# A change to a kernel

A Trainium2 kernel in raw Bass. Each change is traced through the code before it is run; then its result is given, and at the end why.

## The inputs

From the reference program:

~~~python
D_MODEL = 1024
BATCH = 1
SEQ = 512
DEPTH = 1
DEC_BATCH = 8
DEC_SEQ = 1
PAST_LEN = 256
PAGE_SIZE = 128
N_META = 16
MIX_WIDTH = D_MODEL
H_M = 4
D_V_M = MIX_WIDTH // 2 // H_M
D_QK_M = D_V_M // 2
H_DA = 4
D_V_DA = MIX_WIDTH // 2 // H_DA
D_QK_DA = D_V_DA // 2
CHUNK = 128
Q_BLOCK = 128
N_GROUPS = 4
EXPERTS_PER_GROUP = 8
N_EXPERTS = N_GROUPS * EXPERTS_PER_GROUP
TOP_K_IN_GROUP = 2
D_EXPERT = D_MODEL // 4
EPS = 1e-6
FORGET_BIAS = 3.0
PROJ_SIZES = (H_M * D_QK_M, H_M * D_QK_M, H_M * D_V_M, H_M * D_V_M, H_M, H_M,
              H_DA * 2 * D_QK_DA, H_DA * 2 * D_QK_DA, H_DA * D_V_DA)
PROJ_WIDTH = sum(PROJ_SIZES)
kernel_name = 'hymba_mlstm_diffattn_hmoe_step'
~~~

The reference program's inputs, by name, type and shape:

~~~text
x_prompt: float32 [1, 512, 1024]
x_sample: float32 [8, 1, 1024]
cache_k: float32 [1, 20, 128, 4, 128]
cache_v: float32 [1, 20, 128, 4, 128]
state_C: float32 [1, 8, 4, 128, 64]
state_n: float32 [1, 8, 4, 64]
state_m: float32 [1, 8, 4]
page_table: int32 [8, 2]
meta_tokens: float32 [16, 1024]
norm_mix: float32 [1, 1024]
w_in: float32 [1, 1024, 3080]
b_gates: float32 [1, 8]
head_norm_m: float32 [1, 128]
lambda_q1: float32 [1, 64]
lambda_k1: float32 [1, 64]
lambda_q2: float32 [1, 64]
lambda_k2: float32 [1, 64]
head_norm_da: float32 [1, 128]
w_out: float32 [1, 1024, 1024]
norm_ffn: float32 [1, 1024]
w_group: float32 [1, 1024, 4]
b_group: float32 [1, 4]
w_router: float32 [1, 1024, 32]
b_router: float32 [1, 32]
w_gate_e: float32 [1, 32, 1024, 256]
w_up_e: float32 [1, 32, 1024, 256]
w_down_e: float32 [1, 32, 256, 1024]
norm_final: float32 [1024]
~~~

## The kernel

This version passes the check below. Parts that the changes do not touch are left out, as marked.

~~~python
import math
from contextlib import ExitStack
import concourse.bass as bass
from concourse import mybir
D = 1024
SEQ = 512
NMETA = 16
NDEC = 8
PAST = 256
PAGE = 128
NPAGES = PAST // PAGE
NPOOL = 20
H = 4
DQ = 64
DV = 128
# ... lines 16 to 19 left out
KC = D // 128
# ... lines 21 to 53 left out
W_COLS = dict(mqk=0, mv=512, mo=1024, gates=1536, dq=1544, dk=2056, dv=2568)
BLOCKS = ["dv", "dq", "dk", "mqk", "mv", "mo", "wo0", "wo1"]
PROJ = BLOCKS[:6]
FEATURE = ("dq", "dk", "mqk")
UNITS = [(j, h) for j in (4, 0, 1, 2, 3) for h in range(H)]
def nrows(j):
    return 128 if j < NT else N4
# ... lines 61 to 67 stand in the diff
    def block(b):
        items = [("acc", b, m) for m in range(4)] + [("small", b)]
        if b != "dv" and b != "mo":
            items += [("ft", b)]
        if b == "dk":
# ... lines 73 to 77 left out
    order += block("dq") + [("gates",)]
    for m in range(4):
        order += [dk[m], ("decscore", 2 * m), ("decscore", 2 * m + 1)] + ([("rowexp",)] if m == 1 else [])
    mqk, mv, mo = block("mqk"), block("mv"), block("mo")
    halves = lambda items: [part for i in items for part in ([("pre",) + i[1:], i] if i[0] == "acc" else [i])]
# ... lines 83 to 86 left out
    order += dk[4:5] + a[:1] + dk[5:] + [("rows",)]
# ... lines 88 to 92 left out
    for u, work in zip(UNITS, beside):
        if prev:
            order.append(("tp",) + prev)
        order.append(("qk",) + u)
        if summed is not None:
            order.append(("ona", summed))
        order += work
        if normed is not None:
            order.append(("oa", normed))
        normed, summed = summed, None
        if prev:
            order.append(("pv",) + prev)
            whole += [prev[0]] if prev[1] == H - 1 else []
        if ("decsel",) in order and whole and u != UNITS[-1]:
            summed = whole.pop(0)
            order.append(("hsa", summed))
        prev = u
    order += [("oa", normed)] if normed is not None else []
    inner = tuple(i[1] for i in order if i[0] == "hsa")
# ... lines 112 to 117 left out
    order += [("decay", 0)] + more() + [("tp",) + prev, ("mqk_s", 0)] + more() + [("pv",) + prev] + norm("hsa")
    order += [("decay", 1), ("mpa", 0)] + gate() + more() + [("mqk_s", 1)] + norm("ona") + more() + [("mpb", 0), ("decay", 2)]
    order += norm("oa") + gate() + more() + [("mpa", 1)] + gate() + more() + [("mqk_s", 2)] + gate() + more()
    order += [("mpb", 1), ("decay", 3), ("mdec1",)] + more() + [("mpa", 2)] + gate() + more() + [("mqk_s", 3), ("wsk",)] + more()
    order += [("mpb", 2)] + gate() + more() + [("mpa", 3)] + more() + [("mpb", 3)] + more()
    order += [("hs", 0), ("hs", 1), ("on", 0)] + more() + [("hs", 2), ("on", 1), ("mdec2",), ("ot", 0)] + gate()
    for j in range(NTILES):
        order += [(k, j + d) for k, d in (("hs", 3), ("on", 2), ("ot", 1)) if j + d < NTILES]
        norm = [("rt", j - 1), ("xn", j - 1)] if j else []
        order += norm + [("wo", j, 0)] if j == T4 else [("wo", j, 0)] + norm
        order += [("wo", j, 1)] if j < T4 else []
        order += (gate() if j < 2 else []) + (gate() if j < 1 else [])
        order += [("logit", j - 1)] if j else []
        order += [("mdec3",)] if j == 2 else []
    assert not list(fill) and not list(sig)
    order += [("rt", T4), ("xn", T4), ("logit", T4), ("cfin", 0), ("rank",), ("cfin", 1), ("invert",), ("order",), ("weights",)]
    order += [("cfin", 2)]
# ... lines 135 to 140 left out
def banks_of(item):
    kind = item[0]
    if kind == "xt":
        return ("Sa",) if item[1] % 2 == 0 else ("Sb",)
    if kind == "acc":
        return ("a%d" % (item[2] % 2),)
    if kind in ("wo", "wa"):
        return ("a%d" % item[2],)
    if kind == "small":
        return (small_bank(item[1]),)
    if kind == "tp":
        return ("t", "m") if item[1] < NT else ("m",)
    if kind == "tok":
        return ("pt"[item[2] % 2],)
    if kind == "cfin":
        return ("Sa",) if item[1] == 2 else ()
    if kind == "rt":
        return ("Sb" if item[1] < T4 else "Sa",)
    return {"ot": ("Sa",), "gates": ("t", "p"), "ft": ("p",),
            "rct": ("t",), "decsm": ("t",), "dect": ("p",), "decmix": ("t",), "decmix2": ("p",), "decsel": ("t",), "qk": ("Sa", "Sb"), "pv": ("p",),
            "mqk_s": ("Sa", "Sb"), "mpa": ("t",), "mpb": ("p",), "oa": ("t",), "mdec2": ("t",),
            "logit": ("t",), "rank": ("p",), "invert": ("t",)}.get(kind, ())
def fillings():
    count, nth = {}, {}
    for item in ORDER:
# ... lines 166 to 181 left out
def build(nc, x_prompt, x_sample, cache_k, cache_v, state_C, state_n, state_m, page_table, meta_tokens,
# ... lines 183 to 189 left out
    with ctx:
        def sb(name, shape, dt=f32):
            return ctx.enter_context(nc.sbuf_tensor(name, shape, dt))
        def sem(name):
            return ctx.enter_context(nc.semaphore(name))
        def dram(name, shape):
            return nc.dram_tensor(name, shape, f32, kind="Internal").ap()
        tok_rows = dram("tok_rows", (TOK, D))
        x_rows = dram("x_rows", (TOK, D))
        out_rows, end_rows = dram("out_rows", (2 * SECOND, D)), dram("end_rows", (2 * SECOND, D))
# ... lines 200 to 205 left out
        XHT = sb("XHT", [128, 2 * NTILES * D + KC * TOK])
        X = XHT[:, 0:NTILES * D].rearrange("p (j d) -> p j d", d=D)
        HO = XHT[:, NTILES * D:2 * NTILES * D].rearrange("p (j d) -> p j d", d=D)
        hT = XHT[:, 2 * NTILES * D:].rearrange("p (k t) -> p k t", t=TOK)
# ... lines 210 to 212 left out
        MVA = sb("MVA", [128, NTILES, H, DV + 1])
        MO = sb("MO", [128, NTILES, H * DV])
        MK = sb("MK", [128, NTILES, H * DQ])
        ident, ones, tri = sb("ident", [128, 128]), sb("ones", [128, 128]), sb("tri", [128, 128])
        maskneg = sb("maskneg", [128, 128])
        gm, gda = sb("gm", [128, DV]), sb("gda", [128, DV])
        gmix, gffn = sb("gmix", [128, KC]), sb("gffn", [128, KC])
        wr = sb("wr", [128, KC, NGRP + NEXP])
        wg = sb("wg", [128, KC, 36])
# ... lines 222 to 226 left out
        ss, rr = sb("ss", [128, 16]), sb("rr", [128, 16])
        ss8, rr8 = sb("ss8", [128, NTILES, 8]), sb("rr8", [128, NTILES, 8])
        RC = sb("RC", [128, NTILES, 68])
# ... lines 230 to 251 left out
        Wd = sb("Wd", [128, NPAGES, 32])
        dcol = sb("dcol", [64, 8])
        padT = sb("padT", [128, H, N4])
        qk64 = sb("qk64", [64, 2, DQ])
        dr = sb("dr", [N4, 64])
        dqT = FT[:, 0:4 * TOK].rearrange("p (m t) -> p m t", t=TOK)
# ... lines 258 to 264 stand in the diff
        GB = SC[:, 0:H * TOK].rearrange("p (h t) -> p h t", t=TOK)
        WTs = [(SC[:, o:o + 1280], SC[0:NMETA, o + 1280:o + 1280 + TOK]) for o in (2208, 4040)]
        P2 = [SC[:, o:o + 2 * 528].rearrange("p (m s) -> p m s", m=2) for o in (2208, 4040)]
        AT = SC[:, 5096:5096 + 640].rearrange("p (b t) -> p b t", t=128)
        R = SC[:, 4040:4040 + TOK]
        junk = SC[:, 0:D]
        hoflat = HO[:, 3:5, :].rearrange("p a b -> p (a b)")
# ... lines 272 to 277 left out
        gfin = MK[:, :, :].rearrange("p a b -> p (a b)")[:, 0:D]
        kring = [MO[:, n, :] for n in range(5)]
        qring = [MVA[:, n, :, :].rearrange("p h d -> p (h d)")[:, 0:512] for n in range(NTILES)] + [kring[4]]
        vring = kring[:4] + [HO[:, n, 0:512] for n in range(4)]
# ... lines 282 to 284 left out
        sqd, junk2 = dvflat[:, 0:D], dvflat[:, D:2 * D]
        bank = [ctx.enter_context(nc.psum_tensor("bank%d" % n, [128, 512], f32)) for n in (0, 1)]
        Sps = ctx.enter_context(nc.psum_tensor("scores", [128, 2, 1024], f32))
        pt_, pp_ = (ctx.enter_context(nc.psum_tensor(n, [128, 512], f32)) for n in ("bank_t", "bank_p"))
        PS = {"a0": bank[0], "a1": bank[1], "t": pt_, "p": pp_, "m": Sps[:, 1, 896:1024]}
        filled = {b: sem("filled_" + b) for b in ("a0", "a1", "Sa", "Sb", "t", "p", "m")}
        freed = {b: sem("freed_" + b) for b in ("a0", "a1", "Sa", "Sb", "t", "p", "m")}
        x_in = [sem("x_in%d" % j) for j in range(NTILES)]
        wg_in = sem("wg_in")
        const_in, const_made, pad_zeroed = sem("const_in"), sem("const_made"), sem("pad_zeroed")
        gmix_in, ident_made, dr_zeroed, wg_zeroed = sem("gmix_in"), sem("ident_made"), sem("dr_zeroed"), sem("wg_zeroed")
        gfin_in = sem("gfin_in")
        block_in = [sem("block_in%d" % s) for s in range(3)]
        block_used = sem("block_used")
        squares = sem("squares")
        rsq = sem("rsq")
        sums_ready = sem("sums_ready")
        hn_ready = sem("hn_ready")
        act_step, dve_step, pool_step = (sem(n) for n in ("act_step", "dve_step", "pool_step"))
# ... lines 304 to 353 left out
        Wdn = [e[:, 4096:6144].rearrange("p (f n) -> p f n", n=D) for e in eslot]
        XG = [DVt[:, 0:2, :].rearrange("p a b -> p (a b)"), DVt[:, 2:4, :].rearrange("p a b -> p (a b)")]
        mvflat = MVA[:, :, :, :].rearrange("p a b c -> p (a b c)")
        YO = [mvflat[:, 0:D], mvflat[:, D:2 * D]]
        hflat = XHT[:, 2 * NTILES * D:]
# ... lines 359 to 361 left out
        aT = [a.rearrange("p (f t) -> p f t", t=128)
              for a in (FT[:, 6144:6400], MK[:, :, :].rearrange("p a b -> p (a b)")[:, D:D + 256])]
# ... lines 364 to 415 left out
        YG = [WS[:, 3 * D * j:3 * D * j + 2 * D].rearrange("p (c d) -> p c d", c=2) for j in range(NT)]
        XE = [WS[:, 3 * D * j + 2 * D:3 * D * (j + 1)] for j in range(NT)] + [moflat[:, 2052:2116]]
# ... lines 418 to 424 left out
        def before(eng, item, b):
            if NTH[item, b]:
                eng.wait_ge(freed[b.rstrip("2")], NTH[item, b])
        def after(eng, item, b):
            eng.wait_ge(filled[b.rstrip("2")], NTH[item, b] + 1)
        def drained(eng, item, b):
            eng.wait_ge(freed[b.rstrip("2")], NTH[item, b] + 1)
        def late_bank(j, half):
            if j >= 2:
                return Sps[:, j - 2, 512 * half:512 * half + 512]
# ... lines 435 to 440 stand in the diff
        def count(kind, *rest):
            n = 0
            for item in ORDER:
                if item[0] == kind:
                    n += 1
                    if item[1:] == rest:
# ... lines 447 to 459 left out
        UIDX = {u: n for n, u in enumerate(UNITS)}
        block = ctx.enter_context(nc.Block())
        @block.sync
        def _(sp):
            small = [(gffn[:, :], norm_ffn[0].rearrange("(p k) -> p k", k=KC)),
                     (bgi[:, :], b_gates[0, 0:H].rearrange("(h a) -> h a", a=1)),
                     (bgf[:, :], b_gates[0, H:2 * H].rearrange("(h a) -> h a", a=1)),
                     (wr[:, :, 0:NGRP], w_group[0].rearrange("(p k) n -> p k n", k=KC)),
                     (wr[:, :, NGRP:], w_router[0].rearrange("(p k) n -> p k n", k=KC)),
# ... lines 469 to 476 left out
            def load_x(j):
                sp.dma_start(X[:, j, :], x_prompt[0, 128 * j:128 * (j + 1), :]).then_inc(x_in[j], 16)
            def load_block(n):
                b = BLOCKS[n]
                if n >= 3:
                    sp.wait_ge(block_used, n - 2)
# ... lines 483 to 489 stand in the diff
                sp.dma_start(Wgu[w][:, 1], w_up_e[0, e].rearrange("(p k) n -> p k n", k=KC)).then_inc(up_in[w // 2], 16)
            def down(w, e):
                sp.dma_start(Wdn[w], w_down_e[0, e].rearrange("(p f) n -> p f n", f=FC)).then_inc(dn_in[w // 2], 16)
            for j in range(2):
                load_x(j)
            load_block(0)
            for j in range(2, NT):
                load_x(j)
            sp.wait_ge(pad_zeroed, 1)
            sp.dma_start(X[0:NMETA, T4, :], meta_tokens).then_inc(x_in[T4], 16)
            sp.dma_start(X[S0:N4, T4, :], x_sample[:, 0, :]).then_inc(x_in[T4], 16)
            load_block(1)
            sp.wait_ge(dr_zeroed, 1)
            assert len(small) == NCONST
            for dst, src in small:
                sp.dma_start(dst, src, allow_slow_non_contiguous=True).then_inc(const_in, 16)
            load_block(2)
            for item in ORDER:
                kind = item[0]
                if kind == "small" and PROJ.index(item[1]) + 3 < len(BLOCKS):
                    load_block(PROJ.index(item[1]) + 3)
                if kind == "small":
# ... lines 512 to 527 left out
                    elif item[1] == "dv":
# ... lines 529 to 590 left out
                elif last_half(item):
# ... lines 592 to 595 left out
                    sp.dma_start(x_rows[128 * j:128 * j + nrows(j)], X[0:nrows(j), j, :]).then_inc(x_out, 16)
                    if j == 2:
                        drained(sp, ("rt", 1), "Sb")
                        gate(4, 4)
                    elif j == T4:
                        drained(sp, ("rt", 3), "Sb")
                        up(4, 4)
                elif kind == "xn":
# ... lines 604 to 607 left out
                    sp.dma_start(tok_rows[128 * j:128 * j + nrows(j)], HO[0:nrows(j), j, :]).then_inc(xrow_out, 16)
# ... lines 609 to 663 left out
            def further_pair(i):
                ids = [sp.value_load(TE[0:1, bass.DynSlice(2 * i + u, 1)], min_val=0, max_val=NEXP - 1) for u in range(2)]
                second = more - (2 * i + 1)
                def both(load, signal):
# ... lines 668 to 670 left out
                    with sp.If(second < 1):
                        sp.nop().then_inc(signal[0], 16)
# ... lines 673 to 705 left out
        def _(pool):
            steps = [0]
            def link(ins):
                steps[0] += 1
                ins.then_inc(pool_step, 1)
                pool.wait_ge(pool_step, steps[0])
            pool.dma_start(pages[:, :], page_table.rearrange("b p -> (b p)").partition_broadcast(128)).then_inc(ptab_in, 16)
            link(pool.memset(dr[:, :], 0.0))
            pool.nop().then_inc(dr_zeroed, 1)
            link(pool.memset(ident[:, :], 0.0))
            link(pool.affine_select(out=ident[:, :], in_=ident[:, :], compare_op=ALU.not_equal, fill=1.0,
                                    base=0, pattern=[[-1, 128]], channel_multiplier=1))
            pool.nop().then_inc(ident_made, 1)
            link(pool.memset(neghalf[:, :], -0.5))
            roots = [0]
            def decode_masks():
                for m, o in ((mask1, 0), (mask2, 16)):
                    link(pool.memset(m[:, :], 0.0))
                    for g in range(4):
                        link(pool.affine_select(out=m[:, :], in_=m[:, :], compare_op=ALU.not_equal, fill=1.0,
                                                base=-(36 * g + o), pattern=[[-1, H]], channel_multiplier=1))
# ... lines 727 to 731 left out
                pool.nop().then_inc(sel_made, 1)
            def rsqrt(dst, src, width, wait_sem, wait_val):
                pool.wait_ge(wait_sem, wait_val)
                link(pool.tensor_scalar(dst, src, 1.0 / width, EPS, ALU.mult, ALU.add))
# ... lines 736 to 739 left out
            for j in range(NTILES):
                n = nrows(j)
                rsqrt(rr[0:n, j:j + 1], ss[0:n, j:j + 1], D, squares, j + 1)
# ... lines 743 to 767 left out
            pool.nop().then_inc(const_made, 1)
# ... lines 769 to 789 left out
            for item in ORDER:
                kind = item[0]
                if kind == "decay":
# ... lines 793 to 802 left out
                    if h == H - 1:
                        pool.wait_ge(mixed, len(UNITS))
                        link(pool.memset(maskneg[:, :], 0.0))
                        pool.nop().then_inc(sel_made, 1)
# ... lines 807 to 834 left out
            def few_masks():
# ... lines 836 to 842 left out
                pool.nop().then_inc(sel_made, 1)
# ... lines 844 to 854 left out
                pool.nop().then_inc(sel_made, 1)
# ... lines 856 to 892 left out
            pool.nop().then_inc(all_out, 1)
            for k, j in enumerate(LASTLY):
                rsqrt(rr[:, 10 + j:11 + j], ss[:, (15 if j == T4 else 10 + j):][:, 0:1], D, fsq, k + 1 + (k >= LASTLY.index(T4)))
        @block.scalar
        def _(act):
            steps = [0]
            def link(ins):
                steps[0] += 1
                ins.then_inc(act_step, 1)
                act.wait_ge(act_step, steps[0])
            act.dma_start(gmix[:, :], norm_mix[0].rearrange("(p k) -> p k", k=KC)).then_inc(gmix_in, 16)
            act.wait_ge(ident_made, 1)
            link(act.activation(lam[:, 5:6], ident[:, 0:1], ACT.Square))
            for j in range(NTILES):
                n = nrows(j)
                act.wait_ge(x_in[j], 16 if j < NT else 32)
                if j:
                    act.wait_ge(squares, j)
                act.activation(junk[0:n, :], X[0:n, j, :], ACT.Square, accum_out=ss[0:n, j:j + 1]).then_inc(squares, 1)
            def copy(dst, src, scale=1.0):
                return act.activation(dst, src, ACT.Copy, scale=scale)
            for item in ORDER:
                kind = item[0]
                if kind == "gates":
# ... lines 917 to 929 left out
                    link(act.activation(rE[:, :], rE[:, :], ACT.Exp, scale=-1.0))
                    act.activation(rE[:, :], rE[:, :], ACT.Ln, bias=1.0).then_inc(rows_ln, 1)
                elif kind == "acc":
                    b, m = item[1:]
                    if (b, m) == ("dq", 1):
                        g = w_in[0].rearrange("(p k) n -> p k n", k=KC)[:, :, W_COLS["gates"]:W_COLS["gates"] + 8]
                        act.wait_ge(wg_zeroed, 1)
# ... lines 937 to 939 left out
                    src = PS["a%d" % (m % 2)]
                    if b in FEATURE:
                        scale = DQ ** -0.5 if b == "dq" or (b == "mqk" and m >= 2) else 1.0
                        ins = copy(feat[b][:, m, 0:512], src[:, :], scale)
                    elif b == "dv":
                        ins = copy(DVt[:, m, :], src[:, :])
                    elif b == "mv":
                        if m == 0:
                            act.wait_ge(page_used, len(DEC))
                        ins = copy(MVA[:, m, :, 0:DV], src[:, :].rearrange("p (h d) -> p h d", d=DV))
                    else:
                        if m == 0:
                            after(act, ("decsel",), "t")
                        ins = act.activation(MO[:, m, :], src[:, :], ACT.Exp, scale=-1.0)
                    ins.then_inc(freed["a%d" % (m % 2)], 1)
                elif kind == "small":
# ... lines 956 to 958 left out
                    for u in range(2):
                        src = PS[r][64 * u:64 * u + N4, 0:256]
                        cols = slice(256 * u, 256 * u + 256)
                        if b == "dq":
                            ins = copy(tokst[0][0:N4, cols], src, DQ ** -0.5)
                        elif b == "dk":
                            ins = copy(tokst[1][0:N4, cols], src)
                        elif b == "mqk":
                            ins = copy(MK[0:N4, T4, :], src, DQ ** -0.5) if u else copy(MQ4, src)
                        elif b == "dv":
                            ins = copy(DVt[0:N4, T4, cols], src)
                        elif b == "mv":
                            ins = copy(MVA[0:N4, T4, 2 * u:2 * u + 2, 0:DV], src.rearrange("p (h d) -> p h d", d=DV))
                        else:
                            ins = act.activation(MO[0:N4, T4, cols], src, ACT.Exp, scale=-1.0)
                    ins.then_inc(freed[r], 1)
                elif kind == "ft":
                    b = item[1]
                    after(act, item, "p")
                    src = PS["p"][:, 0:4 * N4].rearrange("p (m t) -> p m t", t=N4)
                    copy(vT4[:, :, :] if b == "mv" else feat[b][:, :, 512:TOK], src).then_inc(freed["p"], 1)
# ... lines 980 to 988 left out
                elif kind == "rowexp":
# ... lines 990 to 992 left out
                    act.activation(R[64:64 + H, :], rM[:, :], ACT.Exp, scale=-1.0).then_inc(rows_exp, 1)
# ... lines 994 to 1003 left out
                elif kind == "qk":
# ... lines 1005 to 1012 left out
                    act.activation(P[0:n, 1, 0:w], Sps[0:n, 1, 0:w], ACT.Exp, bias=sums[0:n, 1:2],
                                   accum_out=sums[0:n, 3:4]).then_inc(freed["Sb"], 1)
# ... lines 1015 to 1023 left out
                elif kind == "pv":
# ... lines 1025 to 1032 left out
                    act.activation(HO[0:n, j, 512 + DV * h:512 + DV * (h + 1)], PS["p"][0:n, 0:DV], ACT.Copy,
                                   scale=rsum[0:n, UIDX[j, h]:UIDX[j, h] + 1]).then_inc(freed["p"], 1)
                elif kind == "decay":
# ... lines 1036 to 1041 left out
                    for i in range(NT):
                        act.activation(WT[:, OFF[i]:OFF[i] + 512 - 128 * i], GB[:, h, N4 + 128 * i:TOK], ACT.Exp,
                                       scale=-1.0, bias=RC[:, i, h:h + 1])
# ... lines 1045 to 1047 left out
                elif kind == "mdec1":
                    act.wait_ge(dm_ready, 1)
                    act.activation(dr[S0:N4, 8:16], dr[S0:N4, 16:24], ACT.Exp).then_inc(dm_exp, 1)
                    act.activation(dr[S0:N4, 24:28], dr[S0:N4, 4:8], ACT.Exp, scale=-1.0).then_inc(dm_exp, 1)
                elif item == ("cfin", 2):
                    after(act, item, "Sa")
                    copy(cfin, Sps[:, 0, 0:H * DQ].rearrange("p (h d) -> p h d", d=DQ))
                    copy(nfin, Sps[0:1, 0, 256:512]).then_inc(freed["Sa"], 1)
# ... lines 1056 to 1103 left out
            def first_half(i):
# ... lines 1105 to 1108 left out
                copy(YO[s][:, 0:512], Sps[:, 0, 0:512]).then_inc(y0, 1)
                if i == STATIC - 1:
                    copy(YO[s][:, 512:1024], Sps[:, 0, 512:1024]).then_inc(y1, 1)
            act.wait_ge(table_ready, 1)
            for i in range(STATIC):
# ... lines 1114 to 1121 left out
                copy(aT[s], Sps[:, 1, 512:768].rearrange("p (f t) -> p f t", t=128)).then_inc(at_evac, 1)
            first_half(STATIC - 1)
            def further_pair(i):
# ... lines 1125 to 1127 left out
                copy(aT[0], Sps[:, 1, 512:768].rearrange("p (f t) -> p f t", t=128)).then_inc(at_evac, 1)
                act.wait_ge(dn_filled, i + STATIC)
                copy(Yfar[:, 0:512], Sps[:, 0, 0:512]).then_inc(y0, 1)
# ... lines 1131 to 1140 left out
        def _(dve):
# ... lines 1142 to 1147 left out
            v.memset(X[0:N4, T4, :], 0.0).then_inc(pad_zeroed, 1)
            v.memset(wg[:, :, :], 0.0).then_inc(wg_zeroed, 1)
            link(v.memset(R[:, :], 0.0))
            link(v.memset(padT[:, :, :], 0.0))
            def transposed(item, src_banks, g, j):
                n = nrows(j)
                for half in range(2):
                    b, src = src_banks[half]
# ... lines 1156 to 1172 left out
            def decode_state(kind, item):
                r8 = slice(S0, N4)
                ig, lf = RC[r8, T4, 0:4], RC[r8, T4, 32:36]
                if kind == "mdec1":
# ... lines 1177 to 1182 left out
                    v.nop().then_inc(dw_made, 1)
# ... lines 1184 to 1204 left out
                    v.tensor_reduce(cq[:, :], QB, AX.X, ALU.add).then_inc(qb_used, 1)
                    dve.wait_ge(qb_used, 1)
                    v.tensor_copy(padT[:, :, S0:N4], cq[:, :].rearrange("p (b h) -> p h b", h=H)).then_inc(pad_ready, 1)
                elif kind == "mdec2":
                    after(dve, item, "t")
                    for h in range(H):
                        link(v.tensor_scalar(HO[r8, T4, DV * h:DV * (h + 1)], PS["t"][r8, DV * h:DV * (h + 1)],
                                             dr[r8, 56 + h:57 + h], None, ALU.mult))
                    v.nop().then_inc(freed["t"], 1)
                    for h in range(H):
                        link(v.scalar_tensor_tensor(HO[r8, T4, DV * h:DV * (h + 1)], MVA[r8, T4, h, 0:DV], dr[r8, 52 + h:53 + h],
                                                    HO[r8, T4, DV * h:DV * (h + 1)], ALU.mult, ALU.add))
# ... lines 1217 to 1227 left out
                elif kind == "wsk":
# ... lines 1229 to 1234 left out
                    v.nop().then_inc(wsk_ready, 1)
                else:
                    j, half = item[1:]
                    n = nrows(j)
# ... lines 1239 to 1271 left out
            for item in ORDER:
                kind = item[0]
                if kind == "xt":
                    j = item[1]
                    n = nrows(j)
# ... lines 1277 to 1283 stand in the diff
                    if j == T4:
                        dve.wait_ge(const_made, 1)
                        dve.wait_ge(ptab_in, 16)
                        link(v.tensor_copy(pfl[:, :], pidx[:, :]))
                        link(v.tensor_scalar(pback[:, :], pfl[:, :], -128.0, None, ALU.add))
                        v.tensor_scalar(pages[:, :], pages[:, :], float(PAGE), pfl[:, :], ALU.mult, ALU.add).then_inc(pages_ready, 1)
# ... lines 1290 to 1293 left out
                elif kind == "gates":
                    link(v.memset(HO[0:S0, T4, :], 0.0))
# ... lines 1296 to 1298 left out
                    v.tensor_reduce(lam[:, 0:2], lamv[:, 0:2, :], AX.X, ALU.add).then_inc(lam_sum, 1)
# ... lines 1300 to 1324 left out
                elif kind == "decscore":
# ... lines 1326 to 1328 left out
                    for p in range(NPAGES):
# ... lines 1330 to 1332 left out
                        v.tensor_reduce(Sd[:, p, 8 * b:8 * b + 8], kring[n % 4].rearrange("p (u d) -> p u d", d=DQ),
                                        AX.X, ALU.add).then_inc(page_used, 1)
# ... lines 1335 to 1337 left out
                elif kind == "decsm":
                    dve.wait_ge(qk64_in, 32)
                    link(v.tensor_tensor(qk64[:, 0, :], qk64[:, 0, :], qk64[:, 1, :], ALU.mult))
                    link(v.tensor_reduce(Sq[:, PAST:PAST + 1], qk64[:, 0, :], AX.X, ALU.add))
# ... lines 1342 to 1344 left out
                    v.tensor_reduce(dcol[:, 1:2], Sq[:, 0:PAST + 1], AX.X, ALU.max, negate=True).then_inc(dec_max, 1)
# ... lines 1346 to 1349 left out
                elif kind == "dect":
                    after(dve, item, "p")
                    v.tensor_reduce(Wd[:, :, :], PS["p"][:, 0:128].rearrange("p (a r m) -> p a r m", a=NPAGES, m=2),
                                    AX.X, ALU.add).then_inc(freed["p"], 1)
# ... lines 1354 to 1357 left out
                elif kind == "decsel":
                    dve.wait_ge(decps_in, 16)
                    link(v.tensor_reduce(dr[S0:N4, 48:52], dr[S0:N4, 40:48].rearrange("p (h m) -> p h m", m=2), AX.X, ALU.add))
                    drained(dve, ("small", "dv"), "t")
# ... lines 1362 to 1368 left out
                elif kind == "qk":
# ... lines 1370 to 1379 left out
                    v.tensor_reduce(sums[0:n, 0:2], Sps[0:n, :, 0:w], AX.X, ALU.max, negate=True).then_inc(maxed, 1)
                    drained(dve, item, "Sa")
                    drained(dve, item, "Sb")
# ... lines 1383 to 1387 left out
                elif kind == "mqk_s":
# ... lines 1389 to 1392 left out
                    v.tensor_tensor(WT[:, 0:896], WT[:, 0:896], Sps[:, 0, 0:896], ALU.mult).then_inc(freed["Sa"], 1)
# ... lines 1394 to 1396 left out
                    v.tensor_tensor(WTm[:, N4:TOK], WTm[:, N4:TOK], Sps[0:NMETA, 1, 512:1024], ALU.mult).then_inc(freed["Sb"], 1)
                elif kind in ("mpa", "mpb"):
# ... lines 1399 to 1403 left out
                    for jj, n in (((0, 3), 128),) if kind == "mpa" else (((3, 4), 128), ((4, 5), NMETA)):
                        o = 129 * (jj[0] - (0 if kind == "mpa" else 3))
                        k = jj[1] - jj[0]
                        src = PS[b][0:n, o:o + 129 * k].rearrange("p (j d) -> p j d", d=129)
# ... lines 1408 to 1445 left out
                elif kind == "xn":
# ... lines 1447 to 1449 left out
                    v.tensor_scalar(HO[0:n, j, :], X[0:n, j, :], rr[0:n, 5 + j:6 + j], None, ALU.mult).then_inc(xn_ready, 1)
# ... lines 1451 to 1468 left out
                elif kind == "rank":
# ... lines 1470 to 1484 left out
                    ein, o1, o2, tmp, rest = E8
# ... lines 1486 to 1510 left out
                    v.nop().then_inc(freed["p"], 1)
                elif kind == "invert":
# ... lines 1513 to 1515 left out
                    rows_found(slice(0, EARLY)).then_inc(ids_ready, 1)
                    dve.wait_ge(ids_ready, 1)
                    v.nop().then_inc(freed["t"], 1)
                elif kind == "order":
                    cnt = R192[:, 160:192]
                    one32, extra, key, key2, top, incl, below, rest, xin, xs, pos, d1, d2, q, u_ = e32
# ... lines 1522 to 1556 left out
                    v.nop().then_inc(table_ready, 1)
            def pair_places():
                one32, extra, key, key2, top, incl, below, rest, xin, xs, pos, d1, d2, q, u_ = e32
# ... lines 1560 to 1587 left out
            def late_rows():
# ... lines 1589 to 1596 left out
                rows_found(slice(EARLY, NPAIRS)).then_inc(ids_ready, 1)
# ... lines 1598 to 1609 left out
            def second_half(i):
# ... lines 1611 to 1614 left out
                v.tensor_copy(YO[s][:, 512:1024], Sps[:, 0, 512:1024]).then_inc(y1, 1)
# ... lines 1616 to 1659 left out
            def finish(k):
# ... lines 1661 to 1664 left out
                for c in ((slice(0, 64),) if j == T4 else (slice(0, 512), slice(512, D))):
                    v.scalar_tensor_tensor(XE[j][:, c], XE[j][:, c], rr[:, 10 + j:11 + j], gfew if j == T4 else gfin[:, c],
# ... lines 1667 to 1671 left out
            for i in range(STATIC):
# ... lines 1673 to 1679 left out
                if i == STATIC - 1:
                    dve.wait_ge(few_filled, 1)
                    v.tensor_copy(pwfew, Sps[:, 1, 0:2])
# ... lines 1683 to 1688 left out
            def further_pair(i):
# ... lines 1690 to 1694 left out
                v.tensor_copy(Yfar[:, 512:1024], Sps[:, 0, 512:1024]).then_inc(y1, 1)
# ... lines 1696 to 1710 left out
        def _(pe):
            def transpose_rows(rows, item, j):
                n = nrows(j)
                names = banks_of(item)
                for half in range(2):
                    b = names[min(half, len(names) - 1)]
                    if half == 0 or len(names) == 2:
                        before(pe, item, b)
                    dst = bank[half][:, :] if len(names) == 2 else Sps[:, b == "Sb", 512 * half:512 * half + 512]
                    for k in range(4):
# ... lines 1721 to 1726 stand in the diff
                    mm = pe.matmul(PS["t"][:, 0:2 * pairs], in_onehot[:, n, :],
                                   pair_onehot[:, n].rearrange("p o a -> p (o a)"), start=(n == 0), stop=(n == 9))
                return mm
            def mix_values(dst, rows):
                before(pe, item, dst)
                for b in rows:
# ... lines 1733 to 1739 left out
                    else:
                        mm.then_inc(filled[dst], 1)
                        after(pe, item, dst)
                        pe.nop().then_inc(vpage_used, 2)
            for item in ORDER:
# ... lines 1745 to 1754 stand in the diff
                    before(pe, item, "p")
                    for k in range(KC):
                        for u in range(2):
                            mm = pe.matmul(PS["t"][64 * u:64 * u + 36, 0:256], wg[:, k, :], hT[:, k, 256 * u:256 * u + 256],
                                           start=(k == 0), stop=(k == KC - 1))
                    mm.then_inc(filled["t"], 1)
                    for k in range(KC):
                        mm = pe.matmul(PS["p"][0:36, 0:N4], wg[:, k, :], hT[:, k, 512:TOK], start=(k == 0), stop=(k == KC - 1))
                    mm.then_inc(filled["p"], 1)
                elif kind in ("acc", "pre"):
                    b, m = item[1:]
                    kind = "post" if kind == "acc" and ("pre", b, m) in ORDER else kind
                    ks = dict(acc=range(KC), pre=range(KC // 2), post=range(KC // 2, KC))[kind]
# ... lines 1768 to 1775 stand in the diff
                        drained(pe, ("xt", m), banks_of(("xt", m))[0])
                    for k in ks:
                        if b in FEATURE:
                            mm = pe.matmul(PS[r][:, :], w[:, k, 128 * m:128 * (m + 1)], hT[:, k, 0:512],
                                           start=(k == 0), stop=(k == KC - 1))
                        else:
                            mm = pe.matmul(PS[r][:, :], hT[:, k, 128 * m:128 * (m + 1)], w[:, k, :],
                                           start=(k == 0), stop=(k == KC - 1))
                    if kind != "pre":
                        mm.then_inc(filled[r], 1)
                elif kind == "small":
                    b = item[1]
                    w = blkslot[BLOCKS.index(b) % 3]
                    if b == "dv":
                        drained(pe, ("xt", T4), banks_of(("xt", T4))[0])
                    r = small_bank(b)
                    before(pe, item, r)
                    for k in range(KC):
                        for u in range(2):
                            mm = pe.matmul(PS[r][64 * u:64 * u + N4, 0:256], hT[:, k, 512:TOK],
                                           w[:, k, 256 * u:256 * u + 256], start=(k == 0), stop=(k == KC - 1))
                    mm.then_inc(filled[r], 1)
                    after(pe, item, r)
                    pe.nop().then_inc(block_used, 1)
                elif kind == "ft":
                    b = item[1]
                    drained(pe, ("small", b), "t")
                    before(pe, item, "p")
                    for m in range(4):
                        cols = slice(128 * m, 128 * m + 128)
                        src = (MVA[0:N4, T4, m, 0:DV] if b == "mv" else tokst[0][0:N4, cols] if b == "dq" else
                               tokst[1][0:N4, cols] if b == "dk" else MQ4[:, cols] if m < 2 else
                               MK[0:N4, T4, 128 * (m - 2):128 * (m - 1)])
                        mm = pe.transpose(PS["p"][:, N4 * m:N4 * (m + 1)], src, ident[0:N4, 0:N4])
                    mm.then_inc(filled["p"], 1)
                elif kind == "tok":
# ... lines 1812 to 1817 left out
                    before(pe, item, r)
                    for m in range(m0, 4):
                        mm = pe.transpose(PS[r][:, 128 * (m - m0):128 * (m - m0 + 1)], feat[b][:, m, col(j):col(j) + 128],
                                          ident[:, :])
                    mm.then_inc(filled[r], 1)
                elif kind == "rct":
                    pe.wait_ge(rows_exp, 1)
                    pe.wait_ge(rows_scan, 3)
                    before(pe, item, "t")
                    for j in range(NTILES):
                        n = nrows(j)
                        c0 = N4 + 128 * j if j < NT else 0
                        mm = pe.transpose(PS["t"][0:n, 68 * j:68 * (j + 1)], R[0:68, c0:c0 + n], ident[0:68, 0:68])
                    mm.then_inc(filled["t"], 1)
                elif kind == "decsm":
                    pe.wait_ge(page_used, len(DEC))
                    before(pe, item, "t")
                    for p in range(NPAGES):
                        mm = pe.transpose(PS["t"][0:64, 128 * p:128 * (p + 1)], Sd[:, p, :], ident[:, :])
                    mm.then_inc(filled["t"], 1)
                elif kind == "dect":
                    pe.wait_ge(dec_coef, 1)
                    before(pe, item, "p")
                    for p in range(NPAGES):
                        mm = pe.transpose(PS["p"][:, 64 * p:64 * (p + 1)], Sq[:, 128 * p:128 * (p + 1)], ident[0:64, 0:64])
                    mm.then_inc(filled["p"], 1)
# ... lines 1844 to 1848 left out
                elif kind == "decsel":
# ... lines 1850 to 1854 left out
                    mm.then_inc(filled["t"], 1)
                elif kind == "qk":
# ... lines 1857 to 1863 left out
                    for m in range(2):
# ... lines 1865 to 1874 left out
                        mm.then_inc(filled[("Sa", "Sb")[m]], 1)
                elif kind == "tp":
# ... lines 1877 to 1882 left out
                    pe.transpose(PS["m"][0:NMETA, 0:n], P[0:n, 0, at_:at_ + NMETA], ident[0:n, 0:n]).then_inc(filled["m"], 1)
                    if j < NT:
# ... lines 1885 to 1887 left out
                        mm.then_inc(filled["t"], 1)
                elif kind == "pv":
# ... lines 1890 to 1894 left out
                    if UIDX[j, h] == 0:
                        drained(pe, ("acc", "dv", 3), "a1")
                        drained(pe, ("small", "dv"), "t")
# ... lines 1898 to 1903 left out
                    mm.then_inc(filled["p"], 1)
                elif kind == "mqk_s":
# ... lines 1906 to 1914 left out
                    for i, (half, o) in enumerate(places):
                        if i == 2:
                            mm.then_inc(filled["Sa"], 1)
                            before(pe, item, "Sb")
                        mm = pe.matmul(Sps[:, half, o:o + 512 - 128 * i], kT[:, 128 * i:128 * (i + 1)], qT[:, 128 * i:512],
                                       start=True, stop=True)
                    pe.matmul(Sps[0:NMETA, 1, 384:384 + NMETA], kT[:, 512:512 + NMETA], qT[:, 512:512 + NMETA],
                              start=True, stop=True)
                    pe.matmul(Sps[0:NMETA, 1, 512:1024], kT[:, 512:512 + NMETA], qT[:, 0:512], start=True, stop=True)\
                      .then_inc(filled["Sb"], 1)
                elif kind in ("mpa", "mpb"):
                    h = item[1]
                    WT, WTm = WTs[h % 2]
                    for b in ("Sa", "Sb"):
# ... lines 1929 to 1933 left out
                    before(pe, item, b)
# ... lines 1935 to 1943 left out
                    mm.then_inc(filled[b], 1)
                elif kind == "oa":
                    j = item[1]
                    n = nrows(j)
                    pe.wait_ge(ho_ready, NORMED["ona", j])
                    before(pe, item, "t")
                    for k in range(4):
                        mm = pe.transpose(PS["t"][:, 128 * k:128 * k + n], HO[0:n, j, 512 + 128 * k:640 + 128 * k], ident[0:n, 0:n])
                    mm.then_inc(filled["t"], 1)
                elif kind == "mdec2":
                    pe.wait_ge(pad_ready, 1)
                    before(pe, item, "t")
                    for h in range(H):
                        mm = pe.transpose(PS["t"][0:N4, DV * h:DV * (h + 1)], padT[:, h, :], ident[:, :])
                    mm.then_inc(filled["t"], 1)
                elif kind == "cfin":
                    part = item[1]
                    if part == 0:
                        pe.wait_ge(wsk_ready, 1)
                        before(pe, ("cfin", 2), "Sa")
                    for h in range(2 * part, 2 * part + 2) if part < 2 else ():
                        for j in range(NTILES):
                            n = 128 if j < NT else NMETA
                            pe.matmul(Sps[:, 0, DQ * h:DQ * (h + 1)], MVA[0:n, j, h, 0:DV], MK[0:n, j, DQ * h:DQ * (h + 1)],
                                      start=(j == 0), stop=(j == T4))
                    if part == 2:
                        for j in range(NTILES):
                            n = 128 if j < NT else NMETA
                            mm = pe.matmul(Sps[0:1, 0, 256:512], ones[0:n, 0:1], MK[0:n, j, :], start=(j == 0), stop=(j == T4))
                        mm.then_inc(filled["Sa"], 1)
                elif kind == "ot":
                    j = item[1]
                    n = nrows(j)
                    pe.wait_ge(ho_ready, NORMED["on", j])
                    before(pe, item, "Sa")
                    for k in range(4):
                        mm = pe.transpose(Sps[:, 0, 128 * k:128 * k + n], HO[0:n, j, 128 * k:128 * k + 128], ident[0:n, 0:n])
                    mm.then_inc(filled["Sa"], 1)
                elif kind in ("wa", "wo"):
                    j, half = item[1:]
                    n = nrows(j)
                    if kind == "wa":
# ... lines 1986 to 1992 stand in the diff
                    b = "a%d" % half
                    before(pe, item, b)
                    for k in range(4):
                        if j < T4:
                            mm = pe.matmul(PS[b][0:n, :], rows[:, k, col(j):col(j) + n], blkslot[(6 + half) % 3][:, first + k, :],
                                           start=(k == 0), stop=(k == 3))
                            continue
                        for u in range(2):
                            mm = pe.matmul(PS[b][64 * u:64 * u + n, :], rows[:, k, 512:TOK], blkslot[(6 + u) % 3][:, first + k, :],
                                           start=(k == 0), stop=(k == 3))
                    mm.then_inc(filled[b], 1)
                    if item == ("wo", T4, 0):
                        after(pe, item, b)
                        pe.nop().then_inc(block_used, 2)
                elif kind == "rt":
# ... lines 2008 to 2010 left out
                    transpose_rows(X[:, j, :], item, j)
                elif kind == "logit":
                    j = item[1]
                    n = nrows(j)
                    pe.wait_ge(const_in, 16 * NCONST)
                    drained(pe, ("rt", j), banks_of(("rt", j))[0])
                    before(pe, item, "t")
                    for k in range(KC):
                        mm = pe.matmul(PS["t"][0:n, 0:36], hT[:, k, col(j):col(j) + n], wr[:, k, :],
                                       start=(k == 0), stop=(k == KC - 1))
                    mm.then_inc(filled["t"], 1)
                elif kind == "rank":
                    pe.wait_ge(m_ready, 1)
                    before(pe, item, "p")
# ... lines 2025 to 2029 left out
                    mm.then_inc(filled["p"], 1)
                elif kind == "invert":
                    pe.wait_ge(onehots_ready, 1)
                    before(pe, item, "t")
                    find_rows(first_onehots, EARLY).then_inc(filled["t"], 1)
            def rows_out(src):
                for k in range(KC):
                    mm = pe.transpose(bank[k // 4][:, 128 * (k % 4):128 * (k % 4) + 128], src[:, k:D:KC], ident[:, :])
                return mm
            def gate_up(gu, rows, w, due, evacuated):
                for g, (loaded, done) in enumerate(((gate_in, gate_filled), (up_in, gu_filled))):
                    pe.wait_ge(loaded[w // 2], due)
                    for k in range(KC):
                        if g == 0 and k % 4 == 0:
                            pe.wait_ge(xt_evac, evacuated + (1 if k else 0))
                        for u in range(2):
                            mm = pe.matmul(gu[64 * u:64 * u + 64, DE * g:DE * g + DE], rows[:, k, 64 * u:64 * u + 64],
                                           Wgu[w + u][:, g, k, :], start=(k == 0), stop=(k == KC - 1))
                    mm.then_inc(done, 1)
            def turned(src):
                for f in range(FC):
                    mm = pe.transpose(Sps[:, 1, 512 + 128 * f:640 + 128 * f], src[:, f:DE:FC], ident[:, :])
                return mm
            def down(act_t, w):
                for half in range(2):
                    for f in range(FC):
                        for u in range(2):
                            mm = pe.matmul(Sps[64 * u:64 * u + 64, 0, 512 * half:512 * half + 512],
# ... lines 2058 to 2061 left out
            def xt(i):
# ... lines 2063 to 2078 left out
            for i in range(STATIC):
# ... lines 2080 to 2086 left out
                if i == STATIC - 1:
                    pe.wait_ge(sel_made, 2)
                    pe.matmul(Sps[:, 1, 0:2], pick, pw[0:N4, :, T4], start=True, stop=True).then_inc(few_filled, 1)
# ... lines 2090 to 2156 left out
~~~

## The check

Each version is built for the chip and then run in the instruction-level simulator with its race detector on. The run must end, and the outputs must be finite and agree with the reference within bounds. A version can fail by a data race, a semaphore race, a deadlock, NaN or inf, wrong values, a read of memory that it has not written, or a refusal by the build. The simulator fills memory that was never written with NaN and refuses most reads of bytes that still belong to an earlier tile.

## Change 1, to the kernel above

~~~diff
--- before.py
+++ after.py
@@ -61,7 +61,7 @@
 def col(j):
     return 128 * j
 def schedule():
-    order = [("xt", 0), ("xt", 1)]
+    order = [("xt", 0), ("xt", 1), ("pre", "dv", 0), ("pre", "dv", 1)]
     for m in range(NT):
         order += [("acc", "dv", m)] + ([("xt", m + 2)] if m + 2 < NTILES else [])
     order += [("small", "dv")]
@@ -258,7 +258,7 @@
         dkT = FT[:, 4 * TOK:8 * TOK].rearrange("p (m t) -> p m t", t=TOK)
         mqkT = FT[:, 8 * TOK:12 * TOK].rearrange("p (m t) -> p m t", t=TOK)
         feat = {"dq": dqT, "dk": dkT, "mqk": mqkT}
-        hn = [HO[:, 0, :], HO[:, 1, :]]
+        scale = [HO[:, n, 0:128] for n in range(2)]
         tokst = [HO[:, n // 2, 512 * (n % 2):512 * (n % 2) + 512] for n in range(6)]
         blkslot = [WS[:, 4096 * s:4096 * (s + 1)].rearrange("p (k n) -> p k n", n=512) for s in range(3)]
         SC = WS[:, 12288:18432]
@@ -435,6 +435,8 @@
             return (bank, (pt_, pp_))[j][half][:, :]
         def spread(rows, first):
             return rows[first:first + NDEC].rearrange("b (s d) -> (b s) d", d=64)
+        def loaded(n):
+            return 16 * (n // 3 + 1) + (0 if n % 3 else 16)
         def reuse(eng, done, turns):
             if not (isinstance(turns, int) and turns == 0):
                 eng.wait_ge(done, turns)
@@ -483,7 +485,8 @@
                 src = (w_out[0].rearrange("(k p) n -> p k n", k=KC)[:, :, 512 * int(b[2]):512 * int(b[2]) + 512]
                        if b[:2] == "wo" else
                        w_in[0].rearrange("(p k) n -> p k n", k=KC)[:, :, W_COLS[b]:W_COLS[b] + 512])
-                sp.dma_start(blkslot[n % 3], src).then_inc(block_in[n % 3], 16)
+                for k in (slice(0, 4), slice(4, KC)) if n == 0 else (slice(0, KC),):
+                    sp.dma_start(blkslot[n % 3][:, k], src[:, k]).then_inc(block_in[n % 3], 16)
             def gate(w, e):
                 sp.dma_start(Wgu[w][:, 0], w_gate_e[0, e].rearrange("(p k) n -> p k n", k=KC)).then_inc(gate_in[w // 2], 16)
             def up(w, e):
@@ -1277,7 +1280,10 @@
                     for i in ((0, 1) if j == 0 else (j + 1,) if j + 1 < NTILES else ()):
                         n = nrows(i)
                         dve.wait_ge(rsq, i + 1)
-                        v.tensor_scalar(hn[i % 2][0:n], X[0:n, i, :], rr[0:n, i:i + 1], None, ALU.mult).then_inc(hn_ready, 1)
+                        if i == 0:
+                            dve.wait_ge(ident_made, 1)
+                        v.tensor_scalar(scale[i % 2][0:n, 0:n], ident[0:n, 0:n], rr[0:n, i:i + 1], None, ALU.mult)\
+                            .then_inc(hn_ready, 1)
                     if j == 0:
                         dve.wait_ge(gmix_in, 16)
                     transposed(item, tbanks(item), gmix, j)
@@ -1721,6 +1727,14 @@
                         mm = pe.transpose(dst[:, 128 * k:128 * k + n], rows[0:n, 4 * half + k:D:KC], ident[0:n, 0:n])
                     if len(names) == 2 or half == 1:
                         mm.then_inc(filled[b], 1)
+            def scaled_columns(item, j):
+                n = nrows(j)
+                b = banks_of(item)[0]
+                before(pe, item, b)
+                for k in range(KC):
+                    mm = pe.matmul(Sps[:, b == "Sb", 128 * k:128 * k + n], X[0:n, j, k:D:KC], scale[j % 2][0:n, 0:n],
+                                   start=True, stop=True)
+                mm.then_inc(filled[b], 1)
             def find_rows(buffers, pairs):
                 in_onehot, _, pair_onehot = buffers
                 for n in range(10):
@@ -1745,10 +1759,8 @@
                 kind = item[0]
                 if kind == "xt":
                     j = item[1]
-                    if j == 0:
-                        pe.wait_ge(ident_made, 1)
                     pe.wait_ge(hn_ready, j + 1)
-                    transpose_rows(hn[j % 2], item, j)
+                    scaled_columns(item, j)
                 elif kind == "gates":
                     pe.wait_ge(wg_in, 32)
                     before(pe, item, "t")
@@ -1768,8 +1780,10 @@
                     r = "a%d" % (m % 2)
                     n = BLOCKS.index(b)
                     w = blkslot[n % 3]
-                    if m == 0 and kind != "post":
-                        pe.wait_ge(block_in[n % 3], 16 * (n // 3 + 1))
+                    if m == 0 and b == "dv":
+                        pe.wait_ge(block_in[0], {"pre": 16, "post": 32}[kind])
+                    elif m == 0 and kind != "post":
+                        pe.wait_ge(block_in[n % 3], loaded(n))
                     if kind != "post":
                         before(pe, ("acc", b, m), r)
                     if b == "dv":
@@ -1986,7 +2000,7 @@
                         rows, first = dqT, 4
                         drained(pe, ("oa", j), "t")
                         for bidx in (6, 7):
-                            pe.wait_ge(block_in[bidx % 3], 16 * (bidx // 3 + 1))
+                            pe.wait_ge(block_in[bidx % 3], loaded(bidx))
                     else:
                         rows, first = hT, 0
                         drained(pe, ("ot", j), "Sa")
~~~

### Trace

1. The hunks in order.
   - `order` gains `("pre","dv",0)`, `("pre","dv",1)` after the first two `xt`: PSUM a0 and a1, semaphore `block_in[0]`.
   - `hn` (HO rows 0 and 1, 1024 columns) becomes `scale`, `HO[:, n, 0:128]`.
   - A helper `loaded(n)` gives counts of `block_in`.
   - `load_block(0)` becomes two DMAs, k 0..3 and k 4..7, each adding 16 to `block_in[0]`.
   - DVE writes `ident * rr` into `scale`, waiting `ident_made` at i=0.
   - PE gets `scaled_columns`, with matmuls into Sa or Sb.
   - The PE `xt` branch loses its `ident_made` wait.
   - The dv waits become 16 for `pre` and 32 for `post`; other blocks use `loaded(n)`.
   - The `wa` wait uses `loaded(bidx)`.

2. Which items become halves? `("pre","dv",0)` and `("pre","dv",1)` are in ORDER, so `acc dv 0` and `acc dv 1` turn into "post" with k 4..7; m=2 and m=3 remain "acc" with k 0..7. The new dict is indexed only when `m == 0 and b == "dv"`, hence only with "pre" or "post": no KeyError. `banks_of` returns `()` for "pre", so the numbering of fillings is unchanged. `before(pe, ("acc", b, m), r)` runs once, at the pre; `filled` is incremented once, at the post.

3. Do the open groups disturb each other? pre 0 starts a0 and pre 1 starts a1, different banks; post 0 then adds to a0. The `xt 2` matmuls between the posts use `start=True` in Sps, which is separate from a0 and a1. The Trainium skill says that a first matmul clears the bits of its own bank only, so both partial sums survive.

4. Can the new order deadlock? pre 0 waits `drained(xt 0, Sa)`, pre 1 waits `drained(xt 1, Sb)`. DVE's xt 1 first makes scale for i=2, which needs `rsq >= 3`, hence `x_in[2]`. SP issues `load_x(2)` after `load_block(0)` and needs nothing from PE to do so. Post 0 needs the second weight DMA, already issued. No cycle appears in the printed lines.

5. Is the matmul the right product and legal? The stationary operand `X[0:n, j, k:D:KC]` is [n,128], the moving one is diag(rr) [n,n]; the output is [128,n], X transposed with token column t scaled by rr[t]. This equals the transpose of the old hn. Outputs at 128*k with k 0..3 fill one 2 KiB bank, k 4..7 the next; none crosses. Each is start and stop, so clearing the bank's bits harms no finished output. For T4, n is N4; `X[0:N4, T4, :]` is zeroed before the loads, so its padding rows are finite.

6. Who orders PE's new read of X? ACT waits `x_in[j]` before Square and increments `squares`; Pool waits it through `rsqrt`; DVE waits `rsq`; PE waits `hn_ready >= j + 1`. The load is thus before the matmul. `ident` is likewise covered for PE: DVE waits `ident_made` before the first hn_ready increment.

7. Is `scale` reused too early? i=0 and 1 are written at xt 0; i=2 overwrites `scale[0]` at DVE's xt 1, after xt 0's `transposed`, whose inner lines 1156-1172 are left out. That function has to read the PSUM result of xt 0, and the single `filled[b]` is still attached to the eighth matmul, so the event it had before is kept. For i=4 the same slot 0 is used with n=N4. Every element read is [0:n,0:n], exactly what is written. The bytes lie inside the old `hn`, so later users such as `tokst[0]` meet a smaller earlier reader.

8. Are the new names shadowed? `scale = DQ ** -0.5` is local to ACT, whose code does not read the list. `loaded` is a loop variable inside `gate_up`, its own function, so the outer `loaded(n)` still resolves in the PE body. Assignments in left-out lines cannot be examined.

9. Are the totals right? Slot 0 receives 32 for block 0, then 16 for block 3 and 16 for block 6: 48 and 64. `loaded(3)` is 16*2+16 = 48, `loaded(6)` is 16*3+16 = 64. `loaded(1)` = 16, `loaded(4)` = 32, `loaded(7)` = 48 match slots 1 and 2. Block 3 is issued after `block_used >= 1`, which follows dv's use, and block 6 only after `block_used >= 4`, which follows mqk's use, so 48 is met by one set of increments.

10. What does PE's wait for 16 prove? SP runs `for k in (slice(0, 4), slice(4, KC))`, issuing both DMAs with `.then_inc(block_in[n % 3], 16)` and no wait between. Both are in flight on one semaphore, which can rise from 0 to 32. The pre does `pe.wait_ge(block_in[0], 16)`. Could the 16 consist of, say, 12 engine completions of k 0..3 and 4 of k 4..7? The Trainium skill's DMA page says the engines finish independently, each posting +1, that completion is not FIFO per issuing engine, and that with two DMAs on one semaphore the wait for the first can be filled by the second's early completions. So 16 does not mean the first half has landed.

11. Does another line close this? PE's other waits before pre 0 are `hn_ready`, `freed` and the drained Sa; these follow from x loads, not from the weight DMAs. Nothing else in front of pre 0 depends on `blkslot[0][:, 0:4]`. Compare `x_in[T4]`: two DMAs share it, but ACT waits 32, the full total; likewise `const_in` is waited at 16*NCONST. The new wait is a partial count over two unordered DMAs. The post's 32 is a full total, but comes after the pre's matmuls have read k 0..3.

12. Weighing: arithmetic, banks, totals and buffer reuse close. The open fault is the wait for 16 on `block_in[0]`, which increments of either DMA can meet; this holds on every schedule as an ambiguity, whereas stale weights depend on timing. A data race on the weights is its consequence. The forecast is a semaphore race reported at that wait; the remaining chance is that the simulator treats the two DMAs of SP's queue as ordered.

Verdict before the run: it fails with a semaphore race (chance of passing: 17 in 100).

### Result

The version failed with a semaphore race.

~~~text
SemaphoreRace: PE (I-3675) waits for semaphore $128 block_in0 >= 16, which can be met by SP (I-54) (incremented it to 16) and also by SP (I-55) (incremented it to 32): on hardware the wait may pass after either.
~~~

## Trying a fix

Step 10 already found it: I-54 and I-55 are the two halves of `load_block(0)`, raising `block_in0` to 16 and 32, and PE's `pre` wait for 16 accepts either. The first half needs its own semaphore; `loaded(n)` then returns to one 16 per block.

~~~diff
--- before.py
+++ after.py
@@ -296,4 +296,5 @@
         gfin_in = sem("gfin_in")
         block_in = [sem("block_in%d" % s) for s in range(3)]
+        dv_half_in = sem("dv_half_in")
         block_used = sem("block_used")
         squares = sem("squares")
@@ -437,5 +438,5 @@
             return rows[first:first + NDEC].rearrange("b (s d) -> (b s) d", d=64)
         def loaded(n):
-            return 16 * (n // 3 + 1) + (0 if n % 3 else 16)
+            return 16 * (n // 3 + 1)
         def reuse(eng, done, turns):
             if not (isinstance(turns, int) and turns == 0):
@@ -487,5 +488,6 @@
                        w_in[0].rearrange("(p k) n -> p k n", k=KC)[:, :, W_COLS[b]:W_COLS[b] + 512])
                 for k in (slice(0, 4), slice(4, KC)) if n == 0 else (slice(0, KC),):
-                    sp.dma_start(blkslot[n % 3][:, k], src[:, k]).then_inc(block_in[n % 3], 16)
+                    landed = dv_half_in if n == 0 and k.start == 0 else block_in[n % 3]
+                    sp.dma_start(blkslot[n % 3][:, k], src[:, k]).then_inc(landed, 16)
             def gate(w, e):
                 sp.dma_start(Wgu[w][:, 0], w_gate_e[0, e].rearrange("(p k) n -> p k n", k=KC)).then_inc(gate_in[w // 2], 16)
@@ -1782,5 +1784,5 @@
                     w = blkslot[n % 3]
                     if m == 0 and b == "dv":
-                        pe.wait_ge(block_in[0], {"pre": 16, "post": 32}[kind])
+                        pe.wait_ge(dv_half_in if kind == "pre" else block_in[0], 16)
                     elif m == 0 and kind != "post":
                         pe.wait_ge(block_in[n % 3], loaded(n))
~~~

`dv_half_in` has one increment of 16, for k 0..3. `block_in[0]` gets 16, 32 and 48 from blocks 0, 3 and 6, and block 3 waits for `block_used`. Each wait therefore names one DMA, and PE has waited for both halves before the full-k items. Remaining risks are one more semaphore in the total, and a second fault in the scaled matmuls or left-out lines that the first message hid. These are modest beside a direct cure. Chance of passing: 85 in 100.

The patched version passed the check.

The pass confirms the cause: with `dv_half_in` behind the `pre` wait, the reported race is gone and no second fault shows. The patch cures it at the cost of one more semaphore and keeps what the change set out to do: both halves still load without a wait between them, and the early start on k 0..3 stays. The scaled matmuls passed only together with the rest, so no run proves them alone. The patched version was not run on a chip.

## Why change 1 failed

The rule is in the DMA page of the Trainium skill: each engine posts its own +1, so two DMAs in flight on one semaphore can fill a partial count together. Before the change, block 0 was one DMA, and block 3, next on that semaphore, was issued only after `block_used`. A chip would be exposed too: PE could multiply stale weights in k 0 to 3 (not run).

The trace in hindsight. Step 10 decided it, with step 11 finding no other wait that orders the first weight DMA before the pre. One detail of step 9 is wrong, without effect on the verdict: the blocks 1, 4 and 7 that it sets against slots 1 and 2 all lie in slot 1, since `n % 3` is 1 for each, so it leaves slot 2 uncounted. Recounted for the failing version: slot 1 gives 16, 32 and 48, and slot 2, with blocks 2 and 5, gives 16 and 32, which `loaded(2)` and `loaded(5)` match. The result settles step 12's doubt whether the simulator orders two DMAs of SP's queue: it does not for this wait. Step 7 rested partly on the left-out body of `transposed`, and step 8 could not see assignments in left-out lines; the pass of the patched version supports both, for the simulator only.

To carry over. When two DMAs raise one semaphore, as when one load is split so that compute can start on the first part, check every wait for less than their total. A wait for the first DMA's full count is sound if the second DMA's increments are ordered after that wait, or after the increments that the wait counts; otherwise the count does not show which part has landed, and the early wait needs its own semaphore or the second DMA must be held back.
